# Retiming of the RMS-norm statistics: order inside the residual feed, steps of the row-scale generator, and length of the first mixer's start-up generator

A Trainium2 kernel in Tile, reviewed for correctness before it was run.

## The reference

~~~python
import jax
import jax.numpy as jnp
from jax import lax
import numpy as np
D_MODEL = 2048
BATCH = 1
SEQ = 256
DEPTH = 2
HEAD_DIM = 128
ROPE_THETA = 500000.0
ROPE_DIM = HEAD_DIM // 4
N_MEM = 256
X_HEADS = 4
MOBA_HEADS = 8
MOBA_BLOCK = 256
MOBA_TOPK = 3
MOBA_QCHUNK = 32
NSA_HEADS = 8
NSA_GROUPS = 2
NSA_CMP_LEN = 32
NSA_CMP_STRIDE = 16
NSA_SEL_LEN = 64
NSA_TOPK = 16
NSA_WINDOW = 512
NSA_QCHUNK = 64
WIN_QBLOCK = 128
RET_HEADS = 8
RET_DK = 256
RET_DV = 512
RET_CHUNK = 128
RET_THETA = 10000.0
D_FF = 5632
CONV_WIDTH = 3
N_EVEN = (DEPTH + 1) // 2
N_ODD = DEPTH // 2
RMS_EPS = 1e-6
NEG = -1e30
FORCE = 1e9
AB_SIZES = (MOBA_HEADS * HEAD_DIM,) * 3 + (NSA_HEADS * HEAD_DIM,) + (NSA_GROUPS * HEAD_DIM,) * 6 + (NSA_HEADS * 3,)
AB_COLS = sum(AB_SIZES)
C_SIZES = (RET_HEADS * RET_DK,) * 2 + (RET_HEADS * RET_DV,) * 2
C_COLS = sum(C_SIZES)
kernel_name = 'hybrid_moba_nsa_retention_convffn'
def _split(t, sizes):
    out, start = [], 0
    for s in sizes:
        out.append(t[..., start:start + s])
        start += s
    return out
def _rmsnorm(x, g):
    xf = x.astype(jnp.float32)
    y = xf * lax.rsqrt(jnp.mean(jnp.square(xf), axis=-1, keepdims=True) + RMS_EPS)
    return (y * g.astype(jnp.float32)).astype(x.dtype)
def _heads(t, n):
    B, S, _ = t.shape
    return t.reshape(B, S, n, -1).transpose(0, 2, 1, 3)
def _merge(t):
    B, H, S, d = t.shape
    return t.transpose(0, 2, 1, 3).reshape(B, S, H * d)
def _rope(x, positions, rot_dim, theta):
    half = rot_dim // 2
    inv = jnp.float32(theta) ** (-jnp.arange(half, dtype=jnp.float32) / half)
    ang = positions.astype(jnp.float32)[:, None, :, None] * inv
    cos, sin = jnp.cos(ang), jnp.sin(ang)
    xr = x[..., :rot_dim].astype(jnp.float32)
    x1, x2 = xr[..., :half], xr[..., half:]
    rot = jnp.concatenate([x1 * cos - x2 * sin, x1 * sin + x2 * cos], axis=-1).astype(x.dtype)
    if rot_dim == x.shape[-1]:
        return rot
    return jnp.concatenate([rot, x[..., rot_dim:]], axis=-1)
def _moba(q, k, v):
    B, H, S, d = q.shape
    nb = -(-S // MOBA_BLOCK)
    sp = nb * MOBA_BLOCK
    pad = ((0, 0), (0, 0), (0, sp - S), (0, 0))
    q, k, v = jnp.pad(q, pad), jnp.pad(k, pad), jnp.pad(v, pad)
    kb = k.reshape(B, H, nb, MOBA_BLOCK, d)
    vb = v.reshape(B, H, nb, MOBA_BLOCK, d)
    kmean = jnp.mean(kb.astype(jnp.float32), axis=3)
    gate = jnp.einsum('bhsd,bhnd->bhsn', q.astype(jnp.float32), kmean)
    q_blk = jnp.arange(sp) // MOBA_BLOCK
    past = jnp.arange(nb)[None, :] < q_blk[:, None]
    gate = jnp.where(past, gate, NEG)
    kk = min(MOBA_TOPK, nb)
    g_val, g_idx = lax.top_k(gate, kk)
    g_ok = g_val > NEG / 2
    scale = d ** -0.5
    b_i = jnp.arange(B)[:, None, None, None]
    h_i = jnp.arange(H)[None, :, None, None]
    QC = MOBA_QCHUNK
    def chunk(c):
        s0 = c * QC
        qc = lax.dynamic_slice_in_dim(q, s0, QC, axis=2)
        idx = lax.dynamic_slice_in_dim(g_idx, s0, QC, axis=2)
        ok = lax.dynamic_slice_in_dim(g_ok, s0, QC, axis=2)
        k_sel = kb[b_i, h_i, idx]
        v_sel = vb[b_i, h_i, idx]
        own = s0 // MOBA_BLOCK
        k_own = lax.dynamic_index_in_dim(kb, own, axis=2, keepdims=False)
        v_own = lax.dynamic_index_in_dim(vb, own, axis=2, keepdims=False)
        s_sel = jnp.einsum('bhqd,bhqnkd->bhqnk', qc, k_sel).astype(jnp.float32) * scale
        s_sel = jnp.where(ok[..., None], s_sel, NEG).reshape(B, H, QC, kk * MOBA_BLOCK)
        s_own = jnp.einsum('bhqd,bhkd->bhqk', qc, k_own).astype(jnp.float32) * scale
        q_pos = s0 + jnp.arange(QC)
        k_pos = own * MOBA_BLOCK + jnp.arange(MOBA_BLOCK)
        s_own = jnp.where(k_pos[None, :] <= q_pos[:, None], s_own, NEG)
        p = jax.nn.softmax(jnp.concatenate([s_sel, s_own], axis=-1), axis=-1).astype(v.dtype)
        p_sel = p[..., :kk * MOBA_BLOCK].reshape(B, H, QC, kk, MOBA_BLOCK)
        p_own = p[..., kk * MOBA_BLOCK:]
        return (jnp.einsum('bhqnk,bhqnkd->bhqd', p_sel, v_sel)
                + jnp.einsum('bhqk,bhkd->bhqd', p_own, v_own))
    out = lax.map(chunk, jnp.arange(sp // QC))
    out = out.transpose(1, 2, 0, 3, 4).reshape(B, H, sp, d)
    return out[:, :, :S]
def _compress(t, pe, w1, w2):
    B, G, S, d = t.shape
    f = NSA_CMP_LEN // NSA_CMP_STRIDE
    n_sub = S // NSA_CMP_STRIDE
    n_cmp = n_sub - f + 1
    sub = t.reshape(B, G, n_sub, NSA_CMP_STRIDE, d)
    blocks = jnp.concatenate([sub[:, :, i:i + n_cmp] for i in range(f)], axis=3) + pe
    h = jax.nn.silu(blocks.reshape(B, G, n_cmp, NSA_CMP_LEN * d) @ w1)
    return h @ w2
def _nsa(q, k_c, v_c, k_s, v_s, k_w, v_w, gate_logits, positions, pe_k, w1_k, w2_k, pe_v, w1_v, w2_v):
    B, H, S, d = q.shape
    G = NSA_GROUPS
    R = H // G
    f32 = jnp.float32
    scale = d ** -0.5
    pos = jnp.arange(S)
    kc = _compress(k_c, pe_k, w1_k, w2_k)
    vc = _compress(v_c, pe_v, w1_v, w2_v)
    n_cmp = kc.shape[2]
    qg = q.reshape(B, G, R, S, d)
    s_c = jnp.einsum('bgrsd,bgnd->bgrsn', qg, kc).astype(f32) * scale
    c_ok = (jnp.arange(n_cmp) * NSA_CMP_STRIDE + NSA_CMP_LEN - 1)[None, :] <= pos[:, None]
    p_c = jnp.where(c_ok, jax.nn.softmax(jnp.where(c_ok, s_c, NEG), axis=-1), 0.0)
    o_c = jnp.einsum('bgrsn,bgnd->bgrsd', p_c.astype(vc.dtype), vc)
    n_sel = S // NSA_SEL_LEN
    c_start = np.arange(n_cmp) * NSA_CMP_STRIDE
    s_start = np.arange(n_sel) * NSA_SEL_LEN
    cover = (c_start[:, None] < s_start[None, :] + NSA_SEL_LEN) & (c_start[:, None] + NSA_CMP_LEN > s_start[None, :])
    imp = jnp.einsum('bgrsn,nj->bgsj', p_c, jnp.asarray(cover, f32))
    blk = pos // NSA_SEL_LEN
    j = jnp.arange(n_sel)
    forced = (j[None, :] == 0) | (j[None, :] == blk[:, None]) | (j[None, :] == blk[:, None] - 1)
    imp = jnp.where(forced, FORCE, jnp.where(j[None, :] <= blk[:, None], imp, NEG))
    kk = min(NSA_TOPK, n_sel)
    s_val, s_idx = lax.top_k(imp, kk)
    s_ok = s_val > NEG / 2
    q_rot = _rope(q, positions, ROPE_DIM, ROPE_THETA).reshape(B, G, R, S, d)
    k_s = _rope(k_s, positions, ROPE_DIM, ROPE_THETA)
    k_w = _rope(k_w, positions, ROPE_DIM, ROPE_THETA)
    ksb = k_s.reshape(B, G, n_sel, NSA_SEL_LEN, d)
    vsb = v_s.reshape(B, G, n_sel, NSA_SEL_LEN, d)
    b_i = jnp.arange(B)[:, None, None, None]
    g_i = jnp.arange(G)[None, :, None, None]
    QC = NSA_QCHUNK
    def chunk(c):
        s0 = c * QC
        qc = lax.dynamic_slice_in_dim(q_rot, s0, QC, axis=3)
        idx = lax.dynamic_slice_in_dim(s_idx, s0, QC, axis=2)
        ok = lax.dynamic_slice_in_dim(s_ok, s0, QC, axis=2)
        k_sel = ksb[b_i, g_i, idx]
        v_sel = vsb[b_i, g_i, idx]
        sc = jnp.einsum('bgrqd,bgqnkd->bgrqnk', qc, k_sel).astype(f32) * scale
        k_pos = idx[..., None] * NSA_SEL_LEN + jnp.arange(NSA_SEL_LEN)
        q_pos = s0 + jnp.arange(QC)
        valid = ok[..., None] & (k_pos <= q_pos[:, None, None])
        sc = jnp.where(valid[:, :, None], sc, NEG).reshape(B, G, R, QC, kk * NSA_SEL_LEN)
        p = jax.nn.softmax(sc, axis=-1).astype(v_sel.dtype).reshape(B, G, R, QC, kk, NSA_SEL_LEN)
        return jnp.einsum('bgrqnk,bgqnkd->bgrqd', p, v_sel)
    o_s = lax.map(chunk, jnp.arange(S // QC))
    o_s = o_s.transpose(1, 2, 3, 0, 4, 5).reshape(B, G, R, S, d)
    nqb = S // WIN_QBLOCK
    span = NSA_WINDOW + WIN_QBLOCK
    kv_idx = jnp.arange(nqb)[:, None] * WIN_QBLOCK + jnp.arange(span)[None, :]
    padw = ((0, 0), (0, 0), (NSA_WINDOW, 0), (0, 0))
    k_win = jnp.pad(k_w, padw)[:, :, kv_idx]
    v_win = jnp.pad(v_w, padw)[:, :, kv_idx]
    qb = q_rot.reshape(B, G, R, nqb, WIN_QBLOCK, d)
    sw = jnp.einsum('bgrcqd,bgckd->bgrcqk', qb, k_win).astype(f32) * scale
    q_pos = pos.reshape(nqb, WIN_QBLOCK)
    k_pos = kv_idx - NSA_WINDOW
    dist = q_pos[:, :, None] - k_pos[:, None, :]
    w_ok = (dist >= 0) & (dist < NSA_WINDOW) & (k_pos[:, None, :] >= 0)
    p_w = jax.nn.softmax(jnp.where(w_ok, sw, NEG), axis=-1).astype(v_win.dtype)
    o_w = jnp.einsum('bgrcqk,bgckd->bgrcqd', p_w, v_win).reshape(B, G, R, S, d)
    gates = jax.nn.sigmoid(gate_logits.astype(f32)).reshape(B, S, H, 3).transpose(0, 2, 1, 3).reshape(B, G, R, S, 3)
    o = gates[..., 0:1] * o_c + gates[..., 1:2] * o_s + gates[..., 2:3] * o_w
    return o.reshape(B, H, S, d).astype(q.dtype)
def _mixer_ab(h, positions, w_in, pe_k, w1_k, w2_k, pe_v, w1_v, w2_v, w_out):
    mq, mk, mv, nq, nkc, nvc, nks, nvs, nkw, nvw, ng = _split(h @ w_in, AB_SIZES)
    mq = _rope(_heads(mq, MOBA_HEADS), positions, ROPE_DIM, ROPE_THETA)
    mk = _rope(_heads(mk, MOBA_HEADS), positions, ROPE_DIM, ROPE_THETA)
    o_a = _moba(mq, mk, _heads(mv, MOBA_HEADS))
    o_b = _nsa(_heads(nq, NSA_HEADS), _heads(nkc, NSA_GROUPS), _heads(nvc, NSA_GROUPS),
               _heads(nks, NSA_GROUPS), _heads(nvs, NSA_GROUPS), _heads(nkw, NSA_GROUPS),
               _heads(nvw, NSA_GROUPS), ng, positions, pe_k, w1_k, w2_k, pe_v, w1_v, w2_v)
    o = jnp.concatenate([o_a, o_b.astype(o_a.dtype)], axis=1)
    return _merge(o) @ w_out
def _retention(q, k, v):
    B, H, S, dk = q.shape
    dv = v.shape[-1]
    C = RET_CHUNK
    nch = S // C
    log_g = jnp.log(1.0 - jnp.exp2(-5.0 - jnp.arange(H, dtype=jnp.float32)))
    n = jnp.arange(C, dtype=jnp.float32)
    diff = n[:, None] - n[None, :]
    decay = jnp.where(diff >= 0, jnp.exp(jnp.maximum(diff, 0.0) * log_g[:, None, None]), 0.0)
    q_dec = jnp.exp((n + 1.0) * log_g[:, None])[:, :, None]
    k_dec = jnp.exp((C - 1.0 - n) * log_g[:, None])[:, :, None]
    c_dec = jnp.exp(C * log_g)[:, None, None]
    def to_chunks(t):
        return t.reshape(B, H, nch, C, t.shape[-1]).transpose(2, 0, 1, 3, 4)
    def step(state, xs):
        qi, ki, vi = xs
        intra = jnp.einsum('bhnm,bhmv->bhnv', jnp.einsum('bhnd,bhmd->bhnm', qi, ki) * decay, vi)
        cross = jnp.einsum('bhnd,bhdv->bhnv', qi, state) * q_dec
        state = state * c_dec + jnp.einsum('bhmd,bhmv->bhdv', ki * k_dec, vi)
        return state, intra + cross
    state0 = jnp.zeros((B, H, dk, dv), jnp.float32)
    _, out = lax.scan(step, state0, (to_chunks(q), to_chunks(k), to_chunks(v)))
    return out.transpose(1, 2, 0, 3, 4).reshape(B, H, S, dv)
def _mixer_c(h, positions, w_in, gn_gain, w_out):
    f32 = jnp.float32
    q, k, v, g = _split(h @ w_in, C_SIZES)
    q = _rope(_heads(q, RET_HEADS), positions, RET_DK, RET_THETA).astype(f32)
    k = _rope(_heads(k, RET_HEADS), positions, RET_DK, RET_THETA).astype(f32) * RET_DK ** -0.5
    v = _heads(v, RET_HEADS).astype(f32)
    y = _retention(q, k, v)
    mu = jnp.mean(y, axis=-1, keepdims=True)
    var = jnp.mean(jnp.square(y - mu), axis=-1, keepdims=True)
    y = (y - mu) * lax.rsqrt(var + RMS_EPS) * gn_gain.astype(f32)[None, :, None, :]
    y = _merge(y).astype(h.dtype)
    return (jax.nn.silu(g) * y) @ w_out
def _cross_attn(h, mem_n, w_q, w_kv, w_o):
    q = _heads(h @ w_q, X_HEADS)
    k, v = _split(mem_n @ w_kv, (X_HEADS * HEAD_DIM, X_HEADS * HEAD_DIM))
    k, v = _heads(k, X_HEADS), _heads(v, X_HEADS)
    s = jnp.einsum('bhsd,bhmd->bhsm', q, k).astype(jnp.float32) * HEAD_DIM ** -0.5
    p = jax.nn.softmax(s, axis=-1).astype(v.dtype)
    return _merge(jnp.einsum('bhsm,bhmd->bhsd', p, v)) @ w_o
def _conv_ffn(h, w_up, conv_w, conv_b, w_down):
    S = h.shape[1]
    u = h @ w_up
    up = jnp.pad(u, ((0, 0), (CONV_WIDTH - 1, 0), (0, 0)))
    c = conv_b + sum(conv_w[i] * up[:, i:i + S] for i in range(CONV_WIDTH))
    gate, val = _split(c, (D_FF, D_FF))
    return (jax.nn.silu(gate) * val) @ w_down
def setup_inputs(seed: int = 0) -> dict:
    key = jax.random.key(seed)
    ks = jax.random.split(key, 26)
    f32 = jnp.float32
    def nrm(k, shape, scale):
        return jax.random.normal(k, shape, f32) * scale
    def gain(k, shape):
        return 1.0 + nrm(k, shape, 0.02)
    D = D_MODEL
    positions = (jax.random.randint(ks[2], (BATCH, 1), 0, 1024, dtype=jnp.int32)
                 + jnp.arange(SEQ, dtype=jnp.int32)[None, :])
    return {
        'x': nrm(ks[0], (BATCH, SEQ, D), 1.0),
        'mem': nrm(ks[1], (BATCH, N_MEM, D), 1.0),
        'positions': positions,
        'norm_mix': gain(ks[3], (DEPTH, D)),
        'norm_cross': gain(ks[4], (DEPTH, D)),
        'norm_ffn': gain(ks[5], (DEPTH, D)),
        'norm_mem': gain(ks[6], (D,)),
        'norm_final': gain(ks[7], (D,)),
        'w_in_ab': nrm(ks[8], (N_EVEN, D, AB_COLS), D ** -0.5),
        'cmp_pe_k': nrm(ks[9], (N_EVEN, NSA_CMP_LEN, HEAD_DIM), 0.1),
        'cmp_w1_k': nrm(ks[10], (N_EVEN, NSA_CMP_LEN * HEAD_DIM, HEAD_DIM), (NSA_CMP_LEN * HEAD_DIM) ** -0.5),
        'cmp_w2_k': nrm(ks[11], (N_EVEN, HEAD_DIM, HEAD_DIM), HEAD_DIM ** -0.5),
        'cmp_pe_v': nrm(ks[12], (N_EVEN, NSA_CMP_LEN, HEAD_DIM), 0.1),
        'cmp_w1_v': nrm(ks[13], (N_EVEN, NSA_CMP_LEN * HEAD_DIM, HEAD_DIM), (NSA_CMP_LEN * HEAD_DIM) ** -0.5),
        'cmp_w2_v': nrm(ks[14], (N_EVEN, HEAD_DIM, HEAD_DIM), HEAD_DIM ** -0.5),
        'w_out_ab': nrm(ks[15], (N_EVEN, D, D), D ** -0.5),
        'w_in_c': nrm(ks[16], (N_ODD, D, C_COLS), D ** -0.5),
        'ret_gn': gain(ks[17], (N_ODD, RET_HEADS, RET_DV)),
        'w_out_c': nrm(ks[18], (N_ODD, RET_HEADS * RET_DV, D), (RET_HEADS * RET_DV) ** -0.5),
        'w_q_x': nrm(ks[19], (DEPTH, D, X_HEADS * HEAD_DIM), D ** -0.5),
        'w_kv_x': nrm(ks[20], (DEPTH, D, 2 * X_HEADS * HEAD_DIM), D ** -0.5),
        'w_o_x': nrm(ks[21], (DEPTH, X_HEADS * HEAD_DIM, D), (X_HEADS * HEAD_DIM) ** -0.5),
        'w_up': nrm(ks[22], (DEPTH, D, 2 * D_FF), D ** -0.5),
        'conv_w': nrm(ks[23], (DEPTH, CONV_WIDTH, 2 * D_FF), CONV_WIDTH ** -0.5),
        'conv_b': nrm(ks[24], (DEPTH, 2 * D_FF), 0.02),
        'w_down': nrm(ks[25], (DEPTH, D_FF, D), D_FF ** -0.5),
    }
def reference(x, mem, positions, norm_mix, norm_cross, norm_ffn, norm_mem, norm_final,
              w_in_ab, cmp_pe_k, cmp_w1_k, cmp_w2_k, cmp_pe_v, cmp_w1_v, cmp_w2_v, w_out_ab,
              w_in_c, ret_gn, w_out_c, w_q_x, w_kv_x, w_o_x, w_up, conv_w, conv_b, w_down):
    mem_n = _rmsnorm(mem, norm_mem)
    h = x
    for l in range(DEPTH):
        hn = _rmsnorm(h, norm_mix[l])
        if l % 2 == 0:
            e = l // 2
            h = h + _mixer_ab(hn, positions, w_in_ab[e], cmp_pe_k[e], cmp_w1_k[e], cmp_w2_k[e],
                              cmp_pe_v[e], cmp_w1_v[e], cmp_w2_v[e], w_out_ab[e])
        else:
            o = l // 2
            h = h + _mixer_c(hn, positions, w_in_c[o], ret_gn[o], w_out_c[o])
        h = h + _cross_attn(_rmsnorm(h, norm_cross[l]), mem_n, w_q_x[l], w_kv_x[l], w_o_x[l])
        h = h + _conv_ffn(_rmsnorm(h, norm_ffn[l]), w_up[l], conv_w[l], conv_b[l], w_down[l])
    return _rmsnorm(h, norm_final)
_drawn_inputs = setup_inputs
def setup_inputs(seed=0):
    import zlib
    import numpy as np
    out = dict(_drawn_inputs(seed))
    spreads = {}
    factors = {'norm_cross': 8.0,
     'norm_mem': 8.0,
     'norm_final': 8.013,
     'cmp_pe_k': 8.0,
     'ret_gn': 5.89,
     'norm_ffn': 3.492,
     'conv_b': 3.925}
    for name, (base, spread) in spreads.items():
        noise = np.random.default_rng([zlib.crc32(name.encode()), seed]).standard_normal(out[name].shape)
        drawn = base * np.exp(spread * noise) if base else spread * noise
        out[name] = jnp.asarray(drawn.astype(out[name].dtype))
    for name, factor in factors.items():
        out[name] = (out[name] * factor).astype(out[name].dtype)
    return out
~~~

## The kernel before

This version passed the check below.

Parts that the change does not touch are left out, as marked.

~~~python
from contextlib import ExitStack
from collections import deque
from itertools import chain
import numpy as np
import concourse.bass as bass
import concourse.tile as tile
from concourse import mybir
from concourse._compat import with_exitstack
from concourse.masks import make_identity
F32 = mybir.dt.float32
F32R = mybir.dt.float32r
BF16 = mybir.dt.bfloat16
I32 = mybir.dt.int32
AF = mybir.ActivationFunctionType
ALU = mybir.AluOpType
AX = mybir.AxisListType
P = 128
S = 256
D = 2048
ND = D // P
EPS = 1e-6
NEG = -1e30
D_FF = 5632
NFF = D_FF // P
RET_HEADS = 8
FFN_CHUNKS = ((4, 8, 8, 8, 8, 8), (8, 8, 8, 8, 8, 4))
LOW = 48
MAGIC = 12582912.0
PAR, PAR_END = {}, 0
for _name, _n in (("mix", 32), ("cross", 32), ("mem", 16), ("ffn", 32), ("gn", 32), ("pe_k", 32),
                  ("pe_v", 32), ("conv0", 352), ("conv1", 352), ("final", 16)):
    PAR[_name] = (PAR_END, PAR_END + _n)
    PAR_END += _n
def cols(c0, c1, n):
    return [(c, n) for c in range(c0, c1, n)]
WIDTHS = {
    "w_in_ab": cols(0, 2048, 256) + cols(2048, 3072, 512) + cols(3072, 5376, 256) + [(5376, 280)],
    "w_in_c": cols(0, 4096, 256) + cols(4096, 12288, 512),
    "w_up": cols(0, 2 * D_FF, 256),
    "w_q_x": cols(0, 512, 256),
    "w_kv_x": cols(0, 512, 256) + [(512, 512)],
    "w_out_ab": cols(0, D, 256),
    "w_out_c": cols(0, D, 256),
    "w_o_x": cols(0, D, 256),
    "w_down": cols(0, D, 256),
}
PI_IN = 3.1415925
def pieces(value, n, bits, top):
    out, rest, q = [], float(value), float(top)
    for _ in range(n):
        p = np.floor(rest / q) * q
        out.append(float(p))
        rest -= p
        q /= 2.0**bits
    out.append(float(np.float32(rest)))
    return out
@with_exitstack
def hybrid_kernel(ctx: ExitStack, tc: tile.TileContext, a, out):
    nc = tc.nc
    pe, act, dve, pool = nc.tensor, nc.scalar, nc.vector, nc.gpsimd
    sb = ctx.enter_context(tc.tile_pool(name="sb", bufs=1))
    ps = ctx.enter_context(tc.tile_pool(name="ps", bufs=1, space=bass.MemoryType.PSUM))
    count = [0]
    def new(shape, dt=F32, tag=None, bufs=1):
        count[0] += 1
        name = f"t{count[0]}"
        return sb.tile(shape, dt, name=name, tag=tag or name, bufs=bufs)
    def work(shape=(P, S), tag="w", bufs=10):
        return new(list(shape), F32, tag, bufs)
    def long():
        return new([P, 512], F32, "long", 9)
    def small(n):
        return new([P, n], F32, "small", 10)
    def acc_tile():
        count[0] += 2
        return [ps.tile([P, 512], F32, name=f"acc{count[0] + i}", tag="acc", bufs=4) for i in range(2)]
    def acc_bank():
        count[0] += 1
        return ps.tile([P, 512], F32, name=f"acc{count[0]}", tag="acc", bufs=4)
    def bank():
        count[0] += 1
        return ps.tile([P, 512], F32, name=f"bank{count[0]}", tag="bank", bufs=4)
    def slab_tile():
        return new([P, 2 * S], F32R, "xs", 32)
    ones = new([P, P])
    pool.memset(ones, 1.0)
    ident = new([P, P])
    make_identity(nc, ident)
    eps = new([P, 1])
    pool.memset(eps, EPS)
    ident_bf = new([P, P], BF16)
    stack = new([P, 32])
    spare = new([P, 1])
    def raw_tile():
        return new([P, 1024], F32, "raw", 4)
    par = new([P, PAR_END])
    def load_par(eng, *names):
        c0, c1 = PAR[names[0]][0], PAR[names[-1]][1]
        eng.dma_start(par[:, c0:c1], a["par"][:, c0:c1])
    def gain(name):
        return par[:, PAR[name][0] : PAR[name][1]]
    conv = [gain(f"conv{l}").rearrange("p (i j) -> p i j", i=4) for l in range(2)]
    class Norm:
        def __init__(self):
            self.total, self.first = new([P, S], F32, "total", 1), True
        def add(self, p):
            sq = new([P, 512], F32, "p", 7)
            act.activation(sq, res[p], AF.Square)
            if self.first:
                pool.tensor_add(self.total, sq[:, 0:S], sq[:, S:])
            else:
                pool.tensor_add(self.total, self.total, sq[:, 0:S])
                pool.tensor_add(self.total, self.total, sq[:, S:])
            self.first = False
        def column(self, c=None):
            self.c = rsqrt_of(on_columns(self.total)[:, 0:2], D, c)
            return self.c
        def row_steps(self):
            self.r = new([P, S], F32, "rstd", 2)
            self.column()
            yield
            yield
            act.activation(self.r, on_rows(self.c), AF.Copy)
    def on_columns(*sums):
        b = bank()
        for t in range(2):
            for i, x in enumerate(sums):
                pe.matmul(b[:, t : t + 1], x[:, t * P : (t + 1) * P], ones[:, 0:1], start=(i == 0), stop=(i == len(sums) - 1))
        return b
    def rsqrt_of(sums, n, r=None):
        v = small(2)
        dve.tensor_scalar(v, sums, 1.0 / n, EPS, op0=ALU.mult, op1=ALU.add)
        i = new([P, 2], I32, "smalli", 4)
        dve.tensor_scalar(i, v.bitcast(I32), 1, None, op0=ALU.logical_shift_right)
        r = r.bitcast(I32) if r is not None else new([P, 2], I32, "rcol", 4)
        dve.tensor_scalar(r, i, -1.0, 1597463007.0, op0=ALU.mult, op1=ALU.add)
        r = r.bitcast(F32)
        dve.tensor_scalar_mul(v, v, -0.5)
        for _ in range(3):
            q = small(2)
            dve.tensor_mul(q, r, r)
            dve.tensor_mul(q, q, v)
            dve.scalar_tensor_tensor(r, q, 1.5, r, op0=ALU.add, op1=ALU.mult)
        return r
    def on_rows(col):
        b = bank()
        for t in range(2):
            pe.matmul(b[:, t * P : (t + 1) * P], col[:, t : t + 1].to_broadcast([P, P]), ident, start=True, stop=True)
        return b[:, 0:S]
    def xhat_hi(x, h, gcol):
        act.activation(x[:, 0:S], h, AF.Copy, scale=gcol)
    def xhat_lo(x, h, gcol):
        dve.scalar_tensor_tensor(x[:, S:], h, gcol, x[:, 0:S].bitcast(F32), op0=ALU.mult, op1=ALU.subtract)
    def xhat(h, gcol):
        x = slab_tile()
        xhat_hi(x, h, gcol)
        xhat_lo(x, h, gcol)
        return x
    def split(src):
        x = slab_tile()
        act.activation(x[:, 0:S], src, AF.Copy)
        dve.tensor_sub(x[:, S:], src, x[:, 0:S].bitcast(F32))
        return x
    def low_tile():
        return new([P, 1152], F32R, "wlo", 4)
    class Weight:
        def __init__(self, name, k, layer=0):
            self.flat, self.k = a[name][layer], k
        def part(self, s, m, c0, ncol):
            o = self.k * c0 + s * P * ncol
            return self.flat[o : o + P * m * ncol].rearrange("(p f) -> p f", p=P)
    def weights(w, s0, ns, c0, ncol, o=0, key=2):
        per = 1024 // ncol
        for r0 in range(0, ns, per):
            m = min(per, ns - r0)
            raw, hi, lo = raw_tile(), new([P, 1024], F32R, "whi", 4), low_tile()
            nc.sync.dma_start(raw[:, 0 : m * ncol], w.part(s0 + r0, m, c0, ncol))
            act.activation(hi[:, 0 : m * ncol], raw[:, 0 : m * ncol], AF.Copy)
            at = [i * ncol + (o if r0 + i >= key else 0) for i in range(m)]
            cuts = [0, key, m] if o and key and r0 == 0 else [0, m]
            for i, j in zip(cuts, cuts[1:]):
                c = slice(i * ncol, j * ncol)
                dve.tensor_sub(lo[:, at[i] : at[i] + (j - i) * ncol], raw[:, c], hi[:, c].bitcast(F32))
            for i in range(m):
                yield hi[:, i * ncol : (i + 1) * ncol], lo[:, at[i] : at[i] + ncol]
    def product_b(w, xs, c0, evac, s0=0, n=2):
        run(product_b_steps(weights(w, s0, len(xs), c0, 2 * P, LOW), xs, evac), n=n)
    side = deque()
    def pump(n=2):
        for g in [side[i] for i in range(min(n, len(side)))]:
            if next(g, run) is run:
                side.remove(g)
    def run(*gens, n=2):
        gens = list(gens)
        while gens:
            for g in list(gens):
                if next(g, run) is run:
                    gens.remove(g)
                pump(n)
    def product_b_steps(ws, xs, evac, groups=None, n=None):
        acc = acc_tile()
        n, fine = n or len(xs), groups is None
        for i, ks in enumerate(groups or [range(k, min(k + 8, n)) for k in range(0, n, 8)]):
            k0 = ks[0]
            parts = [next(ws) for _ in ks]
            last = ks[-1] == n - 1
            kj = [(k, j) for k in ks for j in range(2)]
            jk = [(k, j) for j in range(2) for k in ks]
            def upper(order, end):
                for k, j in order:
                    pe.matmul(acc[j], parts[k - k0][0][:, j * P : (j + 1) * P], xs[k], start=(k == 0),
                              stop=(end and k == n - 1))
            def lower(order, end):
                for k, j in order:
                    pe.matmul(acc[j][:, 0:S], parts[k - k0][1][:, j * P : (j + 1) * P], xs[k][:, 0:S], start=False,
                              stop=(end and k == n - 1))
            if i % 2:
                lower(kj, False)
                if fine:
                    yield
                upper(jk if last else kj, last)
            else:
                upper(kj, False)
                if fine:
                    yield
                lower(kj, last)
            if not last:
                yield
        for j in range(2):
            evac(j, acc[j])
    def product_n(ws, xs, accs, evac):
        parts = [next(ws) for _ in xs]
        for j in range(2):
            o = accs[j]
            for k, (hi, lo) in enumerate(parts):
                for i in range(2):
                    pe.matmul(o, hi[:, j * P : (j + 1) * P], xs[k][:, i * S : (i + 1) * S], start=(k == i == 0), stop=False)
            for k, (hi, lo) in enumerate(parts):
                pe.matmul(o, lo[:, j * P : (j + 1) * P], xs[k][:, 0:S], start=False, stop=(k == len(parts) - 1))
            evac(j)
    def product_a(w, xs, c0, ncol, evac, n=2, acc=None):
        run(product_a_steps(w, xs, c0, ncol, evac, acc=acc), n=n)
    def product_a_steps(w, xs, c0, ncol, evac, s0=0, ws=None, n=None, acc=None):
        n = n or len(xs)
        ws = ws or weights(w, s0, n, c0, ncol)
        acc = acc or acc_tile()
        def slab(k, t, hi, lo):
            o = acc[t][:, 0:ncol]
            xh, xl = xs[k][:, t * P : (t + 1) * P], xs[k][:, S + t * P : S + (t + 1) * P]
            pe.matmul(o, xh, hi, start=(k == 0), stop=False)
            pe.matmul(o, xh, lo, start=False, stop=False)
            pe.matmul(o, xl, hi, start=False, stop=(k == n - 1))
        for k in range(0, n - 2, 2):
            for i in range(2):
                hi, lo = next(ws)
                for t in range(2):
                    slab(k + i, t, hi, lo)
            yield
        parts = [next(ws), next(ws)]
        for t in range(2):
            for i in range(2):
                slab(n - 2 + i, t, *parts[i])
            evac(t, acc[t][:, 0:ncol])
    def halves(acc):
        t = work()
        act.activation(t, acc[:, S:], AF.Copy)
        u = work()
        dve.tensor_add(u, acc[:, 0:S], t)
        return u
    def into(dst, acc, row):
        dve.tensor_mul(dst, halves(acc), row)
    res = [new([P, 2 * S]) for _ in range(ND // 2)]
    def slab(s):
        return res[s // 2][:, s % 2 * S : (s % 2 + 1) * S]
    def feed(norm, xs, gains):
        def f(p):
            for s in (2 * p, 2 * p + 1):
                xs[s] = xhat(slab(s), gains[:, s : s + 1])
            norm.add(p)
        return f
    w_ab = Weight("w_in_ab", D)
    xs_mix = []
    held = [[], []]
    SPANS = [range(0, 1), range(1, 2)] + [range(k, k + 2) for k in range(2, ND, 2)]
    ready = [deque(), deque()]
    first = [product_b_steps(iter(ready[i].popleft, None), xs_mix, lambda j, acc, i=i: held[i].append(halves(acc)),
                             groups=SPANS, n=ND) for i in range(2)]
    cst, cmask, tri_f, posi = new([P, 4]), new([P, 2, 16]), work((P, P)), new([P, S], I32, "w", 10)
    def load_x(s0, s1):
        nc.sync.dma_start(res[s0 // 2][:, s0 % 2 * S : (s0 % 2 + s1 - s0) * S], a["x"][:, s0 * S : s1 * S])
    engines = {mybir.EngineType.Activation, mybir.EngineType.DVE, mybir.EngineType.PE}
    with tc.manual_schedule(engines=engines):
        warm = bank()
        for _ in range(8):
            pe.matmul(warm[:, 0:P], ones, ones, start=True, stop=True)
        raws = [None, None]
        for ks in SPANS:
            p, m = ks[0] // 2, len(ks)
            c = slice(ks[0] % 4 * 256, ks[0] % 4 * 256 + 256 * m)
            if ks[0] % 4 == 0:
                his = [new([P, 1024], F32R, "whi", 4) for _ in range(2)]
                los = [low_tile() for _ in range(2)]
            if ks[0] in (0, 4, 14):
                raws = [raw_tile() for _ in range(2)]
            elif ks[0] in (8, 10, 12):
                raws = [new([P, 512], F32, "p", 7) for _ in range(2)]
            d = slice(0, 512) if ks[0] in (8, 10, 12) else c
            if ks[0] == 0:
                load_par(nc.sync, "mix")
            load_x(ks[0], ks[0] + m)
            for q in range(2):
                if ks[0] == 0:
                    nc.scalar.dma_start(raws[q][:, 0:512], w_ab.part(0, 4, 4096 + 256 * q, 256)[:, 0:512])
                elif ks[0] > 1:
                    nc.sync.dma_start(raws[q][:, d], w_ab.part(ks[0] // 4 * 4, 4, 4096 + 256 * q, 256)[:, c])
            if ks[0] == 0:
                act.activation(spare, eps, AF.Copy, scale=eps)
            for s in ks:
                xs_mix.append(slab_tile())
                xhat_hi(xs_mix[s], slab(s), gain("mix")[:, s : s + 1])
            if p == 0:
                dve.tensor_copy(his[0][:, c], raws[0][:, d])
            for s in ks:
                xhat_lo(xs_mix[s], slab(s), gain("mix")[:, s : s + 1])
            for q in range(2):
                if p or q:
                    act.activation(his[q][:, c], raws[q][:, d], AF.Copy)
                dve.tensor_sub(los[q][:, c], raws[q][:, d], his[q][:, c].bitcast(F32))
                ready[q].extend((his[q][:, k : k + 256], los[q][:, k : k + 256]) for k in range(c.start, c.stop, 256))
            for g in first:
                next(g, None)
            if p == 6:
                for t in (cst, cmask.rearrange("p t n -> p (t n)"), tri_f, posi.bitcast(F32), gain("cross"), gain("conv0")):
                    dve.memset(t[:, 0:1], 0.0)
    col = new([P, 2])
    row = new([P, S], F32, "rstd", 2)
    kcv = [long().rearrange("p (g n) -> p g n", g=2) for _ in range(2)]
    tri = new([P, P], BF16)
    def setup_steps():
        load_par(pool, "cross", "pe_v")
        pool.dma_start(tri_f, a["c_tri"])
        dve.tensor_copy(tri, tri_f)
        dve.tensor_copy(ident_bf, ident)
        dve.tensor_reduce(stack, ident.rearrange("p (q c) -> p c q", c=32), axis=AX.X, op=ALU.add)
        pool.dma_start(cmask, a["c_cmask"])
        yield
        load_par(pool, "conv0", "final")
    sin_l, cos_l = {}, {}
    def angle_steps(l, posi=None):
        posi = new([P, S], I32, "w", 10) if posi is None else posi
        pool.dma_start(posi, a["positions"][0].partition_broadcast(P))
        yield
        yield
        x, y, k = work(), work(), work()
        dve.tensor_copy(k, posi)
        dve.tensor_scalar_mul(x, k, cst[:, 1 - l : 2 - l])
        for period, parts in ((two_pi * 4096, pieces(two_pi * 4096, 6, 7, 256.0)),
                              (two_pi, pieces(two_pi, 4, 7, 2.0**-4))):
            dve.tensor_scalar(k, x, 1.0 / period, MAGIC, op0=ALU.mult, op1=ALU.add)
            dve.tensor_scalar(k, k, MAGIC, None, op0=ALU.subtract)
            for i, c in enumerate(parts):
                dve.scalar_tensor_tensor(x, k, -c, x, op0=ALU.mult, op1=ALU.add)
                if i % 3 == 2:
                    yield
        dve.tensor_scalar(y, x, np.pi / 2, -two_pi, op0=ALU.is_gt, op1=ALU.mult)
        dve.scalar_tensor_tensor(y, x, np.pi / 2, y, op0=ALU.add, op1=ALU.add)
        for src, dst in ((x, sin_l), (y, cos_l)):
            dve.tensor_scalar(src, src, PI_IN, -PI_IN, op0=ALU.min, op1=ALU.max)
            dst[l] = new([P, S]) if l else new([P, S], F32, "k", 12)
            act.activation(dst[l], src, AF.Sin)
    two_pi = 2.0 * np.pi
    pool.dma_start(cst, a["c_cols"])
    def softmax(s, spans, scale=1.0, gate=None):
        p = new([P, 512], F32, "p", 7)
        nm, sm, r = small(2), small(2), small(2)
        for t, (c0, c1) in enumerate(spans):
            dve.tensor_reduce(nm[:, t : t + 1], s[:, c0:c1], axis=AX.X, op=ALU.max, negate=True)
        if scale != 1.0:
            dve.tensor_scalar_mul(nm, nm, scale)
# ... lines 380 to 397 left out
    CAUSAL = ((0, P), (P, 3 * P))
# ... lines 399 to 415 left out
    def mem_rms_steps():
# ... lines 417 to 421 left out
            if i == 0:
                dve.tensor_add(total, m[:, 0:S], m[:, S : 2 * S])
            else:
                dve.tensor_add(m[:, 0:S], m[:, 0:S], m[:, S : 2 * S])
                dve.tensor_add(total, total, m[:, 0:S])
            yield
            yield
        c = new([P, 2])
        b = bank()
        for t in range(2):
            pe.matmul(b[:, t : t + 1], total[:, t * P : (t + 1) * P], ones[:, 0:1], start=True, stop=True)
        rsqrt_of(b[:, 0:2], D, c)
        yield
        yield
        act.activation(total, on_rows(c), AF.Copy)
        mem_rms.extend((total, c))
    def cross(l, xs, norm, head_done):
        scale = P**-0.5
        qt, kt = [], []
        def ev_q(j, acc):
            q = new([P, S], F32, "k", 12)
            into(q, acc, norm.r)
            qt.append(q)
        xm = []
        w_q, w_kv, w_o = Weight("w_q_x", D, l), Weight("w_kv_x", D, l), Weight("w_o_x", 512, l)
        def mem_steps():
            ms = []
            for p in range(10):
                if p < 8:
                    ms.append(long())
                    nc.sync.dma_start(ms[p], a["mem"][:, 2 * p * S : (2 * p + 2) * S])
                if p > 1:
                    for s in (2 * p - 4, 2 * p - 3):
                        xm.append(xhat(ms[p - 2][:, s % 2 * S : (s % 2 + 1) * S], gain("mem")[:, s : s + 1]))
                yield
        side.extend((norm.row_steps(), mem_steps()))
        for blk in range(2):
            run(product_b_steps(weights(w_q, 0, ND, 2 * P * blk, 2 * P, LOW), xs, ev_q), n=4)
        while len(xm) < ND:
            pump(4)
        def ev_k(j, acc):
            k = new([P, S], F32, "k", 12)
            into(k, acc, mem_rms[0])
            kt.append(k)
        os, vs = [None] * 4, []
        def head(h):
            yield
            s = bank()
            for t in range(2):
                pe.matmul(s[:, t * S : (t + 1) * S], qt[h][:, t * P : (t + 1) * P], kt[h], start=True, stop=True)
            p = softmax(s, ((0, S), (S, 2 * S)), scale)
            yield
            yield
            yield
            pt = transposed(p, [(t, kb) for kb in range(2) for t in range(2)], S)
            while not vs:
                yield
            o = bank()
            for kb in range(2):
                pe.matmul(o[:, 0:S], vs[kb][:, h * P : (h + 1) * P], pt[:, kb * S : (kb + 1) * S], start=(kb == 0), stop=(kb == 1))
                if kb == 0:
                    yield
            os[h] = split(o[:, 0:S])
        for blk in range(2):
            product_b(w_kv, xm, blk * 2 * P, ev_k, n=4)
            side.extend(head(2 * blk + i) for i in range(2))
        v = [long(), long()]
        product_a(w_kv, xm, 512, 512, lambda t, acc: act.activation(v[t], acc, AF.Copy, scale=mem_rms[1][:, t : t + 1]),
                  n=4)
        vs.extend(v)
        while side:
            pump(4)
        out_product_n(w_o, os, 0, head_done)
    def residual(p, done=None):
        def ev(j, acc):
            r = slab(2 * p + j)
            dve.tensor_add(r, r, acc[:, 0:S])
            dve.tensor_add(r, r, acc[:, S:])
            if j and done is not None:
                done(p)
        return ev
    def out_product(w, xs, s0, done=None):
        for p in range(ND // 2):
            run(product_b_steps(weights(w, s0, len(xs), 2 * P * p, 2 * P, LOW), xs, residual(p, done)))
    def out_product_n(w, xs, s0, done):
        for p in range(ND // 2):
            acc = acc_bank()
            def ev(j):
                if j:
                    dve.tensor_add(res[p], res[p], acc)
                    done(p)
            product_n(weights(w, s0, len(xs), 2 * P * p, 2 * P), xs, [acc[:, 0:S], acc[:, S:]], ev)
            pump()
    def mixer_ab(xs, row, col, kcv):
        w = w_ab
        scale = P**-0.5
        cos_k, cos_q, row_q = new([P, S], F32, "tabs", 3), new([P, S], F32, "tabs", 3), new([P, S], F32, "tabs", 3)
        sin_k = new([32, S])
        def start_steps():
            norm = Norm()
            for p in range(ND // 2):
                norm.add(p)
                yield
            norm.column(col)
            yield
            act.activation(row, on_rows(col), AF.Copy)
            for t in range(2):
                dve.tensor_scalar_mul(vs[:, t, :], vs[:, t, :], col[:, t : t + 1])
            for i in range(2):
                for j in range(2):
                    dve.tensor_mul(kcv[i][:, j, :], held[i][j], row)
            dve.tensor_copy(cos_k, row)
            dve.tensor_mul(cos_k[0:32, :], row[0:32, :], cos_l[0][0:32, :])
            dve.tensor_scalar_mul(cos_q, cos_k, scale)
            dve.tensor_scalar_mul(row_q, row, scale)
            dve.scalar_tensor_tensor(sin_k, sin_l[0][0:32, :], cst[0:32, 2:3], row[0:32, :], op0=ALU.mult, op1=ALU.mult)
        swap = [(i + 16) % 32 for i in range(32)]
        def rotated(dst, u, isq):
            m = work()
            dve.stream_shuffle(m[0:32, :], u[0:32, :], swap)
            dve.tensor_mul(dst, u, cos_q if isq else cos_k)
            dve.scalar_tensor_tensor(m[0:32, :], m[0:32, :], scale if isq else 1.0, sin_k, op0=ALU.mult, op1=ALU.mult)
            dve.tensor_add(dst[0:32, :], dst[0:32, :], m[0:32, :])
        def block(c0, ev):
            product_b(w, xs, c0, ev)
        def compress(i, kind, t, done):
            for _ in range(2):
                yield
            rs = []
            for f in range(8):
                r = new([P, 512], F32, "xs", 32)
                nc.sync.dma_start(r, a["cmp_w1_" + kind][:, 512 * f : 512 * f + 512])
                rs.append(r.rearrange("p (l j) -> p l j", j=P))
                yield
            v = t.rearrange("p g (n l) -> p l g n", l=16)
            es = []
            for f in range(2):
                pe_t = gain("pe_" + kind)[:, 16 * f : 16 * f + 16]
                e = long().rearrange("p (l c) -> p l c", c=32)
                pool.memset(e[:, :, 30:32], 0.0)
                for g in range(2):
                    dve.tensor_add(e[:, :, 15 * g : 15 * g + 15], v[:, :, g, f : f + 15],
                                   pe_t.unsqueeze(2).to_broadcast([P, 16, 15]))
                es.append(e)
            hq = bank()
            w2 = new([P, P], F32, "cmp_w2", 1)
            nc.sync.dma_start(w2, a["cmp_w2_" + kind][0])
            for li in range(8):
                if li % 2 == 0:
                    yield
                for q in range(4):
                    ll = 8 * q + li
                    pe.matmul(hq[32 * q : 32 * q + 32, 0:P], es[ll // 16][:, ll % 16], rs[ll // 4][:, ll % 4, :],
                              start=(li == 0), stop=(li == 7))
            hs4 = work((P, P))
            act.activation(hs4, hq[:, 0:P], AF.Copy)
            yield
            yield
            hp = bank()
            pe.matmul(hp[:, 0:32], hs4, stack, start=True, stop=True)
            yield
            ex = small(32)
            act.activation(ex[:, 0:30], hp[:, 0:30], AF.Exp, scale=-1.0)
            dve.tensor_scalar_add(ex[:, 0:30], ex[:, 0:30], 1.0)
            dve.reciprocal(ex[:, 0:30], ex[:, 0:30])
            if kind == "k":
                hs = small(32)
                dve.tensor_mul(hs[:, 0:30], hp[:, 0:30], ex[:, 0:30])
                yield
                yield
                b = bank()
                pe.matmul(b[:, 0:30], w2, hs[:, 0:30], start=True, stop=True)
                kc = new([P, 2, 15])
                dve.tensor_copy(kc.rearrange("p g n -> p (g n)"), b[:, 0:30])
                done.append(kc)
            else:
                hss = []
                for g in range(2):
                    hs = new([P, 4, 32], F32, "cmp_hs", 2)
                    pool.memset(hs, 0.0)
                    for r in range(4):
                        dve.tensor_mul(hs[:, r, 0:15], hp[:, 15 * g : 15 * g + 15], ex[:, 15 * g : 15 * g + 15])
                    hss.append(hs)
                yield
                yield
                vcs = []
                for g in range(2):
                    b = bank()
                    pe.matmul(b[:, 0:P], hss[g].rearrange("p r n -> p (r n)"), w2, start=True, stop=True)
                    vc = new([P, P])
                    dve.tensor_copy(vc, b[:, 0:P])
                    vcs.append(vc)
                done.append(vcs)
        vs = long().rearrange("p (t c) -> p t c", t=2)
        vw = long().rearrange("p (t c) -> p t c", t=2)
        ks = [long().rearrange("p (g n) -> p g n", g=2) for _ in range(2)]
        gate = new([P, 2, 24])
        def ev_w(t, acc):
            act.activation(vw[:, t, :], acc[:, 0:256], AF.Copy, scale=col[:, t : t + 1])
            dve.tensor_scalar(gate[:, t, :], acc[:, 256:280], col[:, t : t + 1], -1.0, op0=ALU.mult, op1=ALU.mult)
        comp = []
        side.extend((start_steps(), setup_steps(), angle_steps(0, posi)))
# ... lines 624 to 643 left out
        def nsa_group(g, qr, qu):
# ... lines 645 to 668 left out
            smv = sm.rearrange("p (t r) -> p t r", t=2)
            dve.tensor_reduce(smv, e[:, :, :, 0:15], axis=AX.X, op=ALU.add)
            dve.tensor_scalar_max(sm, sm, 1e-30)
            dve.reciprocal(sm, sm)
# ... lines 673 to 751 left out
        return order, os
    def ffn(l, xs, norm, done=None, last=None):
        side.append(norm.row_steps())
        cp = conv[l]
        w_up, w_down = Weight("w_up", D, l), Weight("w_down", D_FF, l)
        def convolved(acc, j):
# ... lines 758 to 761 left out
            dve.tensor_add(t, acc[:, 0:S], t)
            dve.tensor_mul(u[:, 2:], t, norm.r)
            c = work()
            act.activation(c, u[:, 2:], AF.Identity, bias=cp[:, 3, j : j + 1], scale=cp[:, 2, j : j + 1])
            dve.scalar_tensor_tensor(c, u[:, 1 : S + 1], cp[:, 1, j : j + 1], c, op0=ALU.mult, op1=ALU.add)
            dve.scalar_tensor_tensor(c, u[:, 0:S], cp[:, 0, j : j + 1], c, op0=ALU.mult, op1=ALU.add)
            return c
        def up(s0, n):
# ... lines 770 to 794 left out
        else:
            last(w_down, prev[1], prev[0])
    def mixer_c(xs, norm, done):
        w = Weight("w_in_c", D)
        w_out = Weight("w_out_c", 2 * D)
        cos_r, sin_r = new([P, S], F32, "tabs", 3), new([P, S], F32, "tabs", 3)
        def start_steps():
            yield from norm.row_steps()
            dve.tensor_mul(cos_r, cos_l[1], norm.r)
            dve.tensor_mul(sin_r, sin_l[1], norm.r)
        side.append(start_steps())
        def rot_block(c0):
# ... lines 807 to 818 left out
        def head(h, os):
# ... lines 820 to 824 left out
            def ev_v(t, acc):
                sm, v = small(1), new([P, 512], F32, "p", 7)
                act.activation(v, acc, AF.Identity, scale=norm.c[:, t : t + 1], accum_out=sm)
                dve.tensor_scalar_mul(sm, sm, -1.0 / 512)
                act.activation(vh[t], v, AF.Identity, bias=sm)
                dve.scalar_tensor_tensor(vl[t], v, sm, vh[t].bitcast(F32), op0=ALU.add, op1=ALU.subtract)
            product_a(w, xs, 2 * D + h * 512, 512, ev_v)
            y = [long(), long()]
# ... lines 833 to 860 left out
            product_a(w, xs, 2 * D + 4096 + h * 512, 512,
                      lambda t, acc: act.activation(sg[t], acc, AF.Silu, scale=norm.c[:, t : t + 1]))
            def gated():
                while not ready:
# ... lines 865 to 891 left out
    def stage(gains):
        norm, xs = Norm(), [None] * ND
        return norm, xs, feed(norm, xs, gains)
    def mix_out(p, os, done):
        w = Weight("w_out_ab", D)
        ws = chain(weights(w, 8, 8, 2 * P * p, 2 * P, LOW), weights(w, 0, 8, 2 * P * p, 2 * P, LOW, 0))
        return product_b_steps(ws, os, residual(p, done), n=ND)
    def layers():
        os = Ordered(*mixer_ab(xs_mix, row, col, kcv))
        norm, xs, done = stage(gain("cross"))
        run(mix_out(0, os, done), mix_out(1, os, done), n=4)
        assert not any(x is None for x in os.os)
        side.extend((angle_steps(1), mem_rms_steps()))
        for p in range(2, ND // 2):
            run(mix_out(p, os, done), n=4)
        n_ffn, xs_f, done = stage(gain("ffn"))
        cross(0, xs, norm, done)
        n_mix, xs_m, done = stage(gain("mix")[:, ND:])
        ffn(0, xs_f, n_ffn, done)
        norm, xs, done = stage(gain("cross")[:, ND:])
        mixer_c(xs_m, n_mix, done)
        n_ffn, xs_f, done = stage(gain("ffn")[:, ND:])
        cross(1, xs, norm, done)
        def finish(w, xs, s0):
            act.activation(small(1), eps, AF.Sqrt)
            norm, zs = Norm(), []
            for p in range(ND // 2):
                accs = [acc_bank()] if p < 7 else [acc_bank(), acc_bank()]
                z = new([P, 512], F32, "xs", 32)
# ... lines 921 to 923 left out
                def ev(j):
# ... lines 925 to 928 left out
                    elif j:
                        dve.tensor_add(res[p], res[p], accs[0])
                        norm.add(p)
                        for s in (2 * p, 2 * p + 1):
                            scaled(s)
# ... lines 934 to 945 left out
            outs = [turned(0, 0, bank()), turned(1, 0, bank()), turned(0, 1, bank()), turned(1, 1, acc_bank())]
            sums = on_columns(norm.total, sq[:, 0:S], sq[:, S:])[:, 0:2]
            v, c, q = small(2), small(2), small(2)
            dve.tensor_scalar(v, sums, 1.0 / D, EPS, op0=ALU.mult, op1=ALU.add)
            act.activation(c, v, AF.Sqrt)
            dve.reciprocal(c, c)
            dve.tensor_scalar_mul(v, v, -0.5)
            dve.tensor_mul(q, c, c)
            dve.tensor_mul(q, q, v)
            dve.scalar_tensor_tensor(c, q, 1.5, c, op0=ALU.add, op1=ALU.mult)
            for i in range(8):
                g, t = divmod(i, 2)
# ... lines 958 to 988 left out
def features(v):
    return np.ascontiguousarray(v[0].T.reshape(ND, P, S).transpose(1, 0, 2).reshape(P, ND * S))
def laid_out(name, w):
    out = []
# ... lines 993 to 1011 left out
def kernel(**inputs):
# ... lines 1013 to 1018 left out
    for name, v in data.items():
        arrays[f"in_{name}_dram"] = v
        args[name] = nc.dram_tensor(f"in_{name}_dram", v.shape, mybir.dt.from_np(v.dtype), kind="ExternalInput").ap()
    out = nc.dram_tensor("out_0_dram", (1, S, D), F32, kind="ExternalOutput").ap()
# ... lines 1023 to 1027 left out
~~~

## The change

The change moves the norm bookkeeping so that it sits better between the matmul groups. In `feed`, the squares of a finished residual pair are issued before the next product's operands are built, so the running sum on the pool engine starts earlier. `row_steps` gets one extra step before the column sum, giving the last pool additions time to finish before the tensor engine reads the total. In the first mixer the start-up generator is stretched to 14 steps, so that its column sum does not hold up the opening projections.

~~~diff
--- before.py
+++ after.py
@@ -116,8 +116,9 @@
             self.c = rsqrt_of(on_columns(self.total)[:, 0:2], D, c)
             return self.c
         def row_steps(self):
             self.r = new([P, S], F32, "rstd", 2)
+            yield
             self.column()
             yield
             yield
             act.activation(self.r, on_rows(self.c), AF.Copy)
@@ -273,11 +274,11 @@
     def slab(s):
         return res[s // 2][:, s % 2 * S : (s % 2 + 1) * S]
     def feed(norm, xs, gains):
         def f(p):
+            norm.add(p)
             for s in (2 * p, 2 * p + 1):
                 xs[s] = xhat(slab(s), gains[:, s : s + 1])
-            norm.add(p)
         return f
     w_ab = Weight("w_in_ab", D)
     xs_mix = []
     held = [[], []]
@@ -518,10 +519,11 @@
         cos_k, cos_q, row_q = new([P, S], F32, "tabs", 3), new([P, S], F32, "tabs", 3), new([P, S], F32, "tabs", 3)
         sin_k = new([32, S])
         def start_steps():
             norm = Norm()
-            for p in range(ND // 2):
-                norm.add(p)
+            for i in range(14):
+                if i < ND // 2:
+                    norm.add(i)
                 yield
             norm.column(col)
             yield
             act.activation(row, on_rows(col), AF.Copy)
~~~

## The check

The check is the build for the chip, then a run in the instruction-level simulator with its race detector on. The run must end, and the outputs must be finite and agree with the reference within bounds. The ways it can end:

A. it passes
B. a data race: two accesses to the same memory (SBUF, PSUM or DRAM) that nothing orders, a PSUM bank conflict among them
C. a semaphore race: a wait that different increments can meet, or an increment or clear that is not ordered with a wait and can change what the wait sees
D. deadlock or hang: instructions wait on each other for ever, whether the build finds the cycle, the simulator stops, or the run times out
E. NaN or inf turns up in an output or on the way
F. wrong values: finite, but they differ from the reference by more than the check allows
G. a read of memory that was never written or still holds another tile's data, or an access out of bounds
H. the build refuses the kernel: no space, an operand or instruction that the hardware rules do not allow, or a check of the builder such as low-precision accumulation
I. the chip stops the program with an error

## The review, before the run

The kernel builds its program by advancing Python generators. `pump` calls `next` once on each of the first `n` entries of `side`, and `run` pumps once after every step of the main product. Tile orders accesses by the order in which they are issued. The question is therefore whether each reader is still issued after its writer.

**`feed` reorder.** `norm.add(p)` and the two `xhat` calls both only read `res[p]`, which `residual` or `out_product_n` has already updated before calling `done(p)`. The square goes to a "p" tile (7 slots), and `total` is written only by the pool engine. The values are unchanged. Safe.

**`start_steps`, 14 steps.** The eight adds still happen for `i < ND // 2`. `norm.column(col)` moves from the 9th `next` to the 15th, and the row tables move from the 10th to the 16th.
- A 16-slab `product_a_steps` has seven yields, so eight pumps pass per product.
- If the `vs` product runs first and the `ev_w` product second, `ev_w` is issued after 8 + 7 = 15 pumps. `col` is then just written in time.
- The call order is in omitted lines, so this is tight but plausible.
- `angle_steps(0)` starts once `setup_steps` leaves the queue and needs six steps. It is done long before step 16.

**`row_steps`, extra yield.** This place deserves the least trust.
- Before: `next` 1 issues the column, `next` 2 idles, and `next` 3 issues `act.activation(self.r, on_rows(self.c), AF.Copy)`.
- After: `next` 1 only creates `self.r`, `next` 2 issues the column, `next` 3 idles, and `next` 4 issues the activation. Four pumps are needed.

**Consumer in `cross`.** `side.extend((norm.row_steps(), mem_steps()))` is followed at once by `run(product_b_steps(..., ev_q), n=4)`, with no pump between. With 16 slabs there are two groups of eight, and `fine` is true:
1. Group 0 `upper`, yield, pump 1.
2. Group 0 `lower`, yield, pump 2.
3. Group 1 `lower`, yield, pump 3.
4. Group 1 `upper`; `last` is true, so there is no yield and both `evac` calls follow immediately.

Exactly three pumps precede `ev_q`. The old code met this with no slack, and the new code is one short.

At that point `norm.r` exists as a Python attribute, so nothing raises `AttributeError`. `into(q, acc, norm.r)` issues `dve.tensor_mul(dst, halves(acc), row)` on a tile with no earlier write. Both `j` of block 0 do this, for heads 0 and 1. The activation that fills `r` arrives at pump 4, after these reads, so Tile can only order it behind them. No semaphore repairs that.

Entries already in `side` cannot help, because each generator gets at most one `next` per pump. The `n=4` only widens how many generators advance. `weights` does not pump either.

**Other consumers.** `convolved` in `ffn` reads `norm.r`. In `mixer_c`, `start_steps` writes `cos_r` and `sin_r` only after `yield from norm.row_steps()`. Their first products probably have the same three-pump window, but the bodies are partly omitted. `cross(0)` comes first in any case.

**Other checks.** PSUM banks, slot counts and shapes are not altered. The "rstd" tag keeps two slots. `on_columns` still uses one bank with its usual start and stop flags. No arithmetic changes.

**How it shows.** The fault is a read of an "rstd" tile before its first write. The build or the simulator should report it as an unwritten or unallocated read. It could instead surface as NaN in `q`, or as a scheduling cycle, because a tile gets its slot at its first write and that write must follow the read.

Chances: A 6%, B 1%, C 1%, D 8%, E 8%, F 2%, G 66%, H 7%, I 1%.

Forecast: G

## The result

The version read memory that it had not written, or went out of bounds.

~~~text
RuntimeError: Attempt to read data for sbuf tensor t932_4485 (id: 799) accessed memory that's uninitialized
~~~

## The repair

A later version passed the same check. Against the failing version:

~~~diff
--- before.py
+++ after.py
@@ -112,18 +112,19 @@
                 pool.tensor_add(self.total, self.total, sq[:, 0:S])
                 pool.tensor_add(self.total, self.total, sq[:, S:])
             self.first = False
         def column(self, c=None):
             self.c = rsqrt_of(on_columns(self.total)[:, 0:2], D, c)
             return self.c
         def row_steps(self):
             self.r = new([P, S], F32, "rstd", 2)
             yield
+            yield
             self.column()
             yield
             yield
             act.activation(self.r, on_rows(self.c), AF.Copy)
     def on_columns(*sums):
         b = bank()
         for t in range(2):
             for i, x in enumerate(sums):
                 pe.matmul(b[:, t : t + 1], x[:, t * P : (t + 1) * P], ones[:, 0:1], start=(i == 0), stop=(i == len(sums) - 1))
@@ -180,54 +181,64 @@
             at = [i * ncol + (o if r0 + i >= key else 0) for i in range(m)]
             cuts = [0, key, m] if o and key and r0 == 0 else [0, m]
             for i, j in zip(cuts, cuts[1:]):
                 c = slice(i * ncol, j * ncol)
                 dve.tensor_sub(lo[:, at[i] : at[i] + (j - i) * ncol], raw[:, c], hi[:, c].bitcast(F32))
             for i in range(m):
                 yield hi[:, i * ncol : (i + 1) * ncol], lo[:, at[i] : at[i] + ncol]
     def product_b(w, xs, c0, evac, s0=0, n=2):
         run(product_b_steps(weights(w, s0, len(xs), c0, 2 * P, LOW), xs, evac), n=n)
+    fresh = [False]
     side = deque()
     def pump(n=2):
         for g in [side[i] for i in range(min(n, len(side)))]:
             if next(g, run) is run:
                 side.remove(g)
     def run(*gens, n=2):
         gens = list(gens)
         while gens:
             for g in list(gens):
                 if next(g, run) is run:
                     gens.remove(g)
                 pump(n)
     def product_b_steps(ws, xs, evac, groups=None, n=None):
         acc = acc_tile()
         n, fine = n or len(xs), groups is None
+        begin, fresh[0] = fine and fresh[0], False
         for i, ks in enumerate(groups or [range(k, min(k + 8, n)) for k in range(0, n, 8)]):
             k0 = ks[0]
             parts = [next(ws) for _ in ks]
             last = ks[-1] == n - 1
             kj = [(k, j) for k in ks for j in range(2)]
             jk = [(k, j) for j in range(2) for k in ks]
             def upper(order, end):
                 for k, j in order:
                     pe.matmul(acc[j], parts[k - k0][0][:, j * P : (j + 1) * P], xs[k], start=(k == 0),
                               stop=(end and k == n - 1))
             def lower(order, end):
                 for k, j in order:
                     pe.matmul(acc[j][:, 0:S], parts[k - k0][1][:, j * P : (j + 1) * P], xs[k][:, 0:S], start=False,
                               stop=(end and k == n - 1))
             if i % 2:
                 lower(kj, False)
                 if fine:
                     yield
-                upper(jk if last else kj, last)
+                order = jk if last else kj
+                if begin:
+                    upper(order[:8], last)
+                    yield
+                    order = order[8:]
+                upper(order, last)
             else:
-                upper(kj, False)
+                upper(kj[:8], False)
+                if begin:
+                    yield
+                upper(kj[8:], False)
                 if fine:
                     yield
                 lower(kj, last)
             if not last:
                 yield
         for j in range(2):
             evac(j, acc[j])
     def product_n(ws, xs, accs, evac):
         parts = [next(ws) for _ in xs]
@@ -450,18 +461,19 @@
             for p in range(10):
                 if p < 8:
                     ms.append(long())
                     nc.sync.dma_start(ms[p], a["mem"][:, 2 * p * S : (2 * p + 2) * S])
                 if p > 1:
                     for s in (2 * p - 4, 2 * p - 3):
                         xm.append(xhat(ms[p - 2][:, s % 2 * S : (s % 2 + 1) * S], gain("mem")[:, s : s + 1]))
                 yield
         side.extend((norm.row_steps(), mem_steps()))
+        fresh[0] = True
         for blk in range(2):
             run(product_b_steps(weights(w_q, 0, ND, 2 * P * blk, 2 * P, LOW), xs, ev_q), n=4)
         while len(xm) < ND:
             pump(4)
         def ev_k(j, acc):
             k = new([P, S], F32, "k", 12)
             into(k, acc, mem_rms[0])
             kt.append(k)
         os, vs = [None] * 4, []
@@ -514,23 +526,25 @@
             product_n(weights(w, s0, len(xs), 2 * P * p, 2 * P), xs, [acc[:, 0:S], acc[:, S:]], ev)
             pump()
     def mixer_ab(xs, row, col, kcv):
         w = w_ab
         scale = P**-0.5
         cos_k, cos_q, row_q = new([P, S], F32, "tabs", 3), new([P, S], F32, "tabs", 3), new([P, S], F32, "tabs", 3)
         sin_k = new([32, S])
         def start_steps():
             norm = Norm()
-            for i in range(14):
+            for i in range(12):
                 if i < ND // 2:
                     norm.add(i)
                 yield
             norm.column(col)
+            yield
+            yield
             yield
             act.activation(row, on_rows(col), AF.Copy)
             for t in range(2):
                 dve.tensor_scalar_mul(vs[:, t, :], vs[:, t, :], col[:, t : t + 1])
             for i in range(2):
                 for j in range(2):
                     dve.tensor_mul(kcv[i][:, j, :], held[i][j], row)
             dve.tensor_copy(cos_k, row)
             dve.tensor_mul(cos_k[0:32, :], row[0:32, :], cos_l[0][0:32, :])
@@ -748,18 +762,19 @@
                 moba_values(quad, v, 2)
             for pair in range(2):
                 moba_pair(4 * quad + 2 * pair, v)
             if quad == 1:
                 moba_values(quad, v, 4)
         order = list(range(8, 16)) + list(range(0, 8))
         return order, os
     def ffn(l, xs, norm, done=None, last=None):
         side.append(norm.row_steps())
+        fresh[0] = True
         cp = conv[l]
         w_up, w_down = Weight("w_up", D, l), Weight("w_down", D_FF, l)
         def convolved(acc, j):
             t = work()
             act.activation(t, acc[:, S:], AF.Copy)
             u = long()[:, 0 : S + 2]
             pool.memset(u[:, 0:2], 0.0)
             dve.tensor_add(t, acc[:, 0:S], t)
             dve.tensor_mul(u[:, 2:], t, norm.r)
@@ -799,18 +814,19 @@
     def mixer_c(xs, norm, done):
         w = Weight("w_in_c", D)
         w_out = Weight("w_out_c", 2 * D)
         cos_r, sin_r = new([P, S], F32, "tabs", 3), new([P, S], F32, "tabs", 3)
         def start_steps():
             yield from norm.row_steps()
             dve.tensor_mul(cos_r, cos_l[1], norm.r)
             dve.tensor_mul(sin_r, sin_l[1], norm.r)
         side.append(start_steps())
+        fresh[0] = True
         def rot_block(c0):
             us = []
             product_b(w, xs, c0, lambda j, acc: us.append(halves(acc)))
             r = long().rearrange("p (d n) -> p d n", d=2)
             m = work()
             dve.tensor_mul(r[:, 0, :], us[0], cos_r)
             dve.tensor_mul(m, us[1], sin_r)
             dve.tensor_sub(r[:, 0, :], r[:, 0, :], m)
             m = work()
~~~

## Which parts matter

Each of these was run through the same check:

- the repair without its part at lines 121 to 121 (from `self.column()`) of the failing version: passed the check
- the repair without its part at lines 528 to 528 (from `yield`) of the failing version: passed the check
- the repair without its part at lines 757 to 808 (from `cp = conv[l]`) of the failing version: read memory that it had not written, or went out of bounds ("RuntimeError: Attempt to read data for sbuf tensor t1166_5586 (id: 1001) accessed memory that's potentially conflicting with /   - t78_392 (line 67, id: 78)")
- only the part of the repair at lines 121 to 121 (from `self.column()`) of the failing version: read memory that it had not written, or went out of bounds, as before
- only the part of the repair at lines 189 to 204 (from `side = deque()`) of the failing version: read memory that it had not written, or went out of bounds, as before
- only the part of the repair at lines 528 to 528 (from `yield`) of the failing version: read memory that it had not written, or went out of bounds, as before

## Why

**The lines at fault.** The new `yield` in `row_steps`, set against the number of pumps before the first reader of `self.r`.

- **Writer.** After the change, `next` 1 creates `self.r`, `next` 2 runs `self.column()`, `next` 3 is idle and `next` 4 issues `act.activation(self.r, on_rows(self.c), AF.Copy)`. Four pumps are needed; before the change it was three.
- **Reader.** In `cross(0)`, `side.extend((norm.row_steps(), mem_steps()))` is followed at once by the `w_q` product. Its 16 slabs make two groups of eight. `product_b_steps` yields after group 0's `upper`, after its `lower`, and after group 1's `lower`. The last `upper` then runs straight into `evac`. That is three pumps.

So `ev_q` issues `dve.tensor_mul(dst, halves(acc), row)` on `norm.r` before the activation that fills it has been issued. Dependencies follow issue order, so the write is placed behind the read, and no semaphore can correct that.

**The message.** "uninitialized" fits this tile. The tag "rstd" has two slots. `row` takes one, and the tile of `cross(0)` takes the other, which nothing in the lines shown has written yet. The number t932 cannot be counted out, because lines are left out.

A second message supports the reading. With the two `fresh[0] = True` of `ffn` and `mixer_c` removed, the tool named t1166 as conflicting with t78. The names up to t78 can be counted:

- t1 to t7 are the constants and `par`, t8 to t15 are `res`, t16 to t19 are `cst` to `posi`, and `warm` takes 20.
- After the nine spans the counter stands at 31, 32, 34, 42, 44, 52, 56, 64 and 68. The eight `work` tiles of the four `halves` evacuations bring it to 76.
- `col` is t77 and `row` is t78.

So t1166 read a slot that still held `row`. In the lines shown, the third "rstd" tile is the one in `ffn(0)`.

**The repair.** `fresh` marks the first product after a `row_steps` has been queued. In that product `begin` adds a yield inside each `upper`, which makes five pumps. `row_steps` itself grows to five steps, so the write is issued before `evac` with no step to spare. This is a cure: the order of write and read is restored.

**What the runs of parts decide.**

- The repair's extra `yield` in `row_steps` is not needed; without it the check passes. Alone it only makes five steps against three pumps, and it fails.
- With the five-step `row_steps`, the flags of `ffn` and `mixer_c` cannot both go; they were not taken out one at a time. Without that part the run fails on a slot that still holds another tile.
- Lines 189 to 204 alone declare and read the flag. They add no yield and never set it true, so the failure stays.
- The two yields after `norm.column(col)` are neither needed nor enough.
- The reordered `feed` stays in the repaired version and does no harm.

**Not settled.** Whether `range(14)` is safe was never run apart from the rest. The tables behind it are numbered far below t932 (`cos_k` is t82), so this message is not about them. Whether `mixer_c` would fail by itself is not shown. Removing the one added `yield` in `row_steps` should also cure this read, since it restores three steps against three pumps, as in the passing version; not run.

## On a chip

By the code, yes: the multiply is issued ahead of the activation that fills its scale, so on a chip it would use whatever bytes the slot held. In `cross(0)` that would be leftovers, so the results would be wrong. If the first product of `ffn(0)` also pumps too few times, which the lines shown do not settle for this version, it would use the row scale of the first mixer. Nothing shown says the chip would raise an error, and no chip run is shown.

## The review in hindsight

The review named the cause and the letter. The deciding step was counting both sides: "Exactly three pumps precede `ev_q`" against four calls of `next` until the activation. It also closed the way out through `side`, since each generator gets at most one `next` per pump.

Its guess that the other consumers "probably have the same three-pump window" is in part supported for `ffn`: the run that named t1166 against t78 had a five-step `row_steps`, so it shows fewer than five pumps there, not exactly three. For `mixer_c` the context lines of the repair speak against it: `rot_block` reads `cos_r` after `product_b` has returned, and by then `run` has pumped a fourth time.

One place was left open: the 14-step start-up generator was called "tight but plausible" on an assumed call order. The order is in lines left out, so that caution is fair. No run isolates it.

The review left open whether the build or the simulator would object, and whether the report would say unwritten or unallocated. The two slots of "rstd" could have told more: a second tile gets a slot never written, a third gets one that held `row`.

## What to carry to other kernels

When side work is issued by stepping generators, an added `yield` moves every later write one step back. Count the steps to the write and the pumps that reach the generator before the first read, for each consumer of that generator. An attribute that already holds a tile does not mean the tile has been written. If the old version met the count exactly, one more step breaks it unless one more pump reaches the generator before the first read too, at every place where the count was exact.
